# A change to a kernel

A Trainium2 kernel in raw Bass. Each change is traced through the code before it is run; then its result is given, and at the end why.

## The inputs

From the reference program:

~~~python
D_MODEL = 1024
BATCH = 1
SEQ = 256
DEPTH = 2
NORM_EPS = 1e-6
GLA_HEADS = 4
GLA_DV = D_MODEL // 8
GLA_DK = GLA_DV // 2
GLA_LOWRANK = 16
GLA_TAU = 16.0
GLA_CHUNK = 64
NSA_HEADS = 8
NSA_KV_GROUPS = 2
NSA_HEAD_DIM = D_MODEL // 16
CMP_BLOCK = 32
CMP_STRIDE = 16
CMP_HIDDEN = 4 * NSA_HEAD_DIM
SEL_BLOCK = 64
N_SELECT = 8
WINDOW = 512
Q_BLOCK = 128
D_INNER = 2 * D_MODEL
SSM_HEAD_DIM = 64
SSM_HEADS = D_INNER // SSM_HEAD_DIM
SSM_GROUPS = 4
SSM_STATE = 128
CONV_K = 4
SSM_CHUNK = 64
CONV_CH = D_INNER + 2 * SSM_GROUPS * SSM_STATE
FFN_DENSE = ((8 * D_MODEL // 3 + 127) // 128) * 128
N_EXPERTS = 8
TOP_K = 2
FFN_EXPERT = 7 * D_MODEL // 2
N_EVEN = (DEPTH + 1) // 2
N_ODD = DEPTH // 2
HYB_SPLITS = (GLA_HEADS * GLA_DK, GLA_HEADS * GLA_DK, GLA_HEADS * GLA_DV, GLA_LOWRANK, GLA_HEADS * GLA_DV,
              NSA_HEADS * NSA_HEAD_DIM, 6 * NSA_KV_GROUPS * NSA_HEAD_DIM, 3 * NSA_HEADS)
HYB_IN = sum(HYB_SPLITS)
SSM_SPLITS = (D_INNER, CONV_CH, SSM_HEADS)
def setup_inputs(seed=0):
    out = dict(first_inputs(seed))
    for name, value in second_inputs(seed + 1).items():
        if name != "x":
            out[name + "_2"] = value
    return out
def setup_inputs(seed=0):
    import zlib
    import numpy as np
    out = dict(_drawn_inputs(seed))
    spreads = {}
    factors = {'gla_gk_bias': 5.784,
     'gla_out_norm': 2.71,
     'nsa_cmp_pe': 5.432,
     'dense_mod_b': 3.024,
     'ssm_conv_b': 5.208,
     'ssm_d': 3.36,
     'moe_mod_b': 2.785,
     'norm1_g_2': 3.643,
     'ev_conv_b_2': 8.0,
     'ev_ln_g_2': 7.684,
     'ev_ln_b_2': 8.0,
     'ev_lq1_2': 6.696,
     'ev_lk1_2': 8.0,
     'ev_lq2_2': 8.0,
     'ev_lk2_2': 8.0,
     'ev_subln_g_2': 6.443,
     'od_hy_short_b_2': 8.0,
     'od_hy_b1_2': 8.0,
     'od_hy_freq1_2': 8.0,
     'od_hy_b2_2': 8.0,
     'od_hy_freq2_2': 8.0,
     'od_dn_alog_f_2': 8.0,
     'od_dn_dtb_f_2': 6.907,
     'od_dn_dtb_b_2': 3.666,
     'od_dn_norm_g_2': 8.0}
    for name, (base, spread) in spreads.items():
        noise = np.random.default_rng([zlib.crc32(name.encode()), seed]).standard_normal(out[name].shape)
        drawn = base * np.exp(spread * noise) if base else spread * noise
        out[name] = jnp.asarray(drawn.astype(out[name].dtype))
    for name, factor in factors.items():
        out[name] = (out[name] * factor).astype(out[name].dtype)
    return out
~~~

## The kernel

This version passes the check below. Parts that the changes do not touch are left out, as marked.

~~~python
from contextlib import ExitStack
import concourse.bass as bass
from concourse import mybir
import numpy as np
F32 = mybir.dt.float32
F32R = mybir.dt.float32r
U32 = mybir.dt.uint32
ALU = mybir.AluOpType
ACT = mybir.ActivationFunctionType
AX = mybir.AxisListType
MUL, ADD, SUB, MAX, MIN = ALU.mult, ALU.add, ALU.subtract, ALU.max, ALU.min
SLOT = 2048
SLOTS = 646
RING = 4
ARENA = 24300
PARTS = 3
SMALL = [
    ("c", 8), ("hyb_norm", 8), ("hyb_mod_b", 24), ("gk_bias", 2), ("gla_norm", 1), ("pe", 32),
    ("cmp_w2", 256), ("gk_up", 256), ("dense_norm", 8), ("dense_mod_b", 24), ("ssm_norm", 8),
    ("ssm_mod_b", 24), ("conv_w", 96), ("conv_b", 24), ("dt_bias", 32), ("a_log", 32), ("ssm_d", 16),
    ("gate_norm", 16), ("moe_norm", 8), ("moe_mod_b", 24), ("router", 64), ("final_norm", 8),
    ("c2", 16), ("ada_b0", 48), ("ada_b1", 48), ("norm1", 16), ("norm2", 16), ("ev_conv_w", 124),
# ... lines 23 to 26 left out
CONST = [
# ... lines 28 to 31 left out
def offsets(table):
    at, n = {}, 0
    for name, k in table:
        at[name] = (n, k)
        n += k
    return at, n
class Prog:
    def __init__(self, nc, ctx, tag):
        self.nc = nc
        self.q = {e: [] for e in "TVAGS"}
        self.n = {e: 0 for e in "TVAGS"}
        self.sem = {e: ctx.enter_context(nc.semaphore("s" + tag + "_" + e)) for e in "TVAGS"}
        self.pend = {e: [] for e in "TVAGS"}
    def last(self, names):
        return [(self.sem[e], self.n[e]) for e in names if self.n[e]]
    def op(self, e, fn, after=(), chain=True, inc=True, sem=None):
# ... lines 48 to 50 left out
        while stack:
# ... lines 52 to 54 left out
            if isinstance(a, str):
                waits += self.last(a)
            elif isinstance(a, tuple) and len(a) == 2 and isinstance(a[1], int):
                waits.append(a)
            else:
                stack += list(a)
        if chain and e in "VAG" and self.n[e]:
# ... lines 62 to 73 left out
    def when(self, e, flag, ready, sub):
        self.q[e].append((self.pend[e] + [ready], (flag, sub), None))
        self.pend[e] = []
    def barrier(self):
        for e in "TVAG":
            for o in "TVAG":
                if o != e and self.n[o]:
                    self.pend[e].append((self.sem[o], self.n[o]))
# ... lines 82 to 102 left out
def program(nc, W, CS, SM, XIN, OUT, stage=99, dbg=None):
    with ExitStack() as ctx:
        def sb(name, shape, dt=F32):
            return ctx.enter_context(nc.sbuf_tensor(name, shape, dt))
        P = Prog(nc, ctx, "")
        P2 = Prog(nc, ctx, "2")
        cur = [P]
        def op(*a, **k):
            return cur[0].op(*a, **k)
        def last(names):
            return cur[0].last(names)
        co, ncst = offsets(CONST)
# ... lines 115 to 118 left out
        XT = sb("XT", [128, 8, 512])
        HT = sb("HT", [128, 8, 512])
        SC = sb("SC", [128, 24])
        banks = [ctx.enter_context(nc.psum_tensor(f"ps{i}", [128, 512], F32)) for i in range(8)]
        def cs(name, a=0, b=None, p=(0, 128)):
            o, k = co[name]
            return cst[p[0]:p[1], o + a:o + (k if b is None else b)]
        def sm(name, a=0, b=None, p=(0, 128)):
            o, k = so[name]
            return sml[p[0]:p[1], o + a:o + (k if b is None else b)]
        class Arena:
            at, size, n, ap, ctx = 0, 0, 0, None, None
            def layout(self, size=ARENA, parts=()):
                if self.ctx is not None:
                    self.ctx.close()
                self.ctx = ExitStack()
                ctx.callback(self.ctx.close)
                self.at, self.size = 0, size
                self.n += 1
                self.ap = self.ctx.enter_context(nc.sbuf_tensor(f"AR{self.n}", [128, size], F32))
                return [self.ctx.enter_context(nc.sbuf_tensor(f"FR{self.n}_{i}", [128, k], F32R)) for i, k in enumerate(parts)]
            def get(self, size, pat=None, **kw):
                a = self.ap[:, self.at:self.at + size]
                self.at += size
                assert self.at <= self.size, self.at
                return a.rearrange(pat, **kw) if pat else a
        ar = Arena()
        def bc(ap, shape):
            return ap.broadcast_to(list(shape))
        def tt(out, a, b, o, after="", e="V", chain=True):
            return op(e, lambda g: g.tensor_tensor(out, a, b, o), after, chain)
        def stt(out, a, s, b, o0, o1, after="", chain=True):
            return op("V", lambda g: g.scalar_tensor_tensor(out=out, in0=a, scalar=s, in1=b, op0=o0, op1=o1), after, chain)
        def ts(out, a, s1, o0, s2=None, o1=None, after="", e="V", chain=True):
            if o1 is None:
                return op(e, lambda g: g.tensor_scalar(out, a, s1, None, o0), after, chain)
            return op(e, lambda g: g.tensor_scalar(out, a, s1, s2, o0, o1), after, chain)
        def vcp(out, a, after="", e="V", chain=True):
            return op(e, lambda g: g.tensor_copy(out, a), after, chain)
        def red(out, a, o, after="", neg=None):
            return op("V", lambda g: g.tensor_reduce(out, a, AX.X, o, negate=neg), after)
        def rec(out, a, after=""):
            return op("V", lambda g: g.reciprocal(out, a), after)
        def act(out, a, f, after="", bias=None, scale=1.0, accum=None, chain=True):
            kw = {"scale": scale}
            if bias is not None:
                kw["bias"] = bias
            if accum is not None:
                kw["accum_out"] = accum
            return op("A", lambda g: g.activation(out, a, f, **kw), after, chain)
        def acp(out, a, after="", chain=True):
            return act(out, a, ACT.Copy, after, chain=chain)
        def memset(out, v, after="", e="V"):
            return op(e, lambda g: g.memset(out, v), after)
        def mm(out, pairs, after="", first=True, final=True, loose=False, inc=True):
            n = len(pairs)
            tok = None
            for i, (l, r) in enumerate(pairs):
                kw = {"start": first and i == 0, "stop": final and i == n - 1}
                if loose:
                    kw["skip_group_check"] = True
                tok = op("T", lambda g, l=l, r=r, kw=kw: g.matmul(out, l, r, **kw),
                         after if i == 0 else "", inc=inc and i == n - 1)
            return tok
        ident = cs("ident")
        def tr(out, a, after="", idn=None):
            return op("T", lambda g: g.transpose(out, a, ident if idn is None else idn), after)
        class Bank:
            def __init__(self, i):
                self.ap, self.w, self.busy = banks[i], None, False
            def free(self, tok):
                self.w, self.busy = tok, False
        pool = [Bank(i) for i in range(8)]
        turn = [0]
        def take():
            for _ in range(8):
                b = pool[turn[0] % 8]
                turn[0] += 1
                if not b.busy:
                    b.busy = True
                    return b
            raise ValueError("no free bank")
        dsem = [ctx.enter_context(nc.semaphore(f"d{i}")) for i in range(RING)]
# ... lines 202 to 205 left out
        def slot(name, again=0):
            order.append((name, taken.get((name, again), 0)))
            taken[name, again] = taken.get((name, again), 0) + 1
            s = Slot()
            s.i = total[0]
            total[0] += 1
            s.ap = ring[:, s.i % RING, :]
            s.tok = (dsem[s.i % RING], 16 * (s.i // RING + 1))
            s.k8 = s.ap.rearrange("p (k c) -> p k c", k=8)
            free_at.append(None)
            loads.append(s.i)
            def release(tok, i=s.i):
                free_at[i] = tok
            s.release = release
            return s
        free_at, loads = [], []
        s_in = [ctx.enter_context(nc.semaphore(f"s_in{i}")) for i in range(4)]
        s_out = ctx.enter_context(nc.semaphore("s_out"))
        t_c, t_s, t_x, t_x2 = [(s, 16) for s in s_in]
        op("A", lambda g: g.dma_start(sml[:, :], SM), sem=(s_in[1], 16), chain=False)
        op("A", lambda g: g.dma_start(cst[:, :], CS), sem=(s_in[0], 16), chain=False)
        op("A", lambda g: g.dma_start(XT[:, :, 0:256], XIN[0].rearrange("(k p) t -> p k t", p=128)), sem=(s_in[2], 16), chain=False)
        op("A", lambda g: g.dma_start(XT[:, :, 256:512], XIN[1].rearrange("(k p) t -> p k t", p=128)), sem=(s_in[3], 16), chain=False)
# ... lines 229 to 245 left out
        def silu_cols():
            act(SC[:, 0:8], sm("c"), ACT.Silu)
            return act(SC[:, 8:24], sm("c2"), ACT.Silu)
        MODS = {n: (sb("M_" + n, [128, nt, nc_]), sb("N_" + n, [128, 2, 8, nc_])) for n, nt, nc_ in
# ... lines 250 to 253 left out
        def ada(name, bias, norms):
            M, N = MODS[name]
# ... lines 256 to 292 left out
        def background(n):
            while n and todo:
                n -= 1
                if next(todo[0][1]):
                    todo.pop(0)
        def modulation(name):
            while any(m == name for m, _ in todo):
                background(1)
            cm[0] = name
        def rstd(out, src, n, after=""):
            act(out, src, ACT.Sqrt, after, bias=eps[0:out.shape[0], :], scale=1.0 / n)
            return rec(out, out, "A")
        def norm_mod(dst, T, i, shift_at, plain=None, R=None):
            R = ar.get(512) if R is None else R
            M, N = MODS[cm[0]]
# ... lines 308 to 311 left out
            for k in range(8):
                for h in range(T // 256):
# ... lines 314 to 316 left out
                    if plain is None:
                        act(dst[:, k, c], dst[:, k, c], ACT.Identity, t, bias=M[:, shift_at + k, h:h + 1], chain=False)
        def proj(s, c0, n, out, a, b, after=""):
            return mm(out, [(s.k8[:, k, c0:c0 + n], HT[:, k, a:b]) for k in range(8)], [s.tok, after])
        def proj_tm(s, c0, n, out, t0, after=""):
            return mm(out, [(HT[:, k, t0:t0 + 128], s.k8[:, k, c0:c0 + n]) for k in range(8)], [s.tok, after])
        def residual(m, ps, gate_at, T, after):
            for h in range(T // 256):
                c = slice(h * 256, h * 256 + 256)
                t = stt(XT[:, m, c], ps[:, c], MODS[cm[0]][0][:, gate_at + m, h:h + 1], XT[:, m, c], MUL, ADD, after, chain=False)
            return t
        def down256(name, nslots, rhs, ready, gate_at, ahead=0):
            acc = [take() for _ in range(4)]
            for i in range(nslots):
                down_slot(slot(name), i, nslots, acc, rhs, ready)
                background(ahead)
            finish256(acc, gate_at)
# ... lines 334 to 346 left out
        def finish256(acc, gate_at):
            for m in range(8):
                t = residual(m, acc[m // 2].ap[:, (m % 2) * 256:(m % 2) * 256 + 256], gate_at, 256, "TA")
                if m % 2:
                    acc[m // 2].free(t)
        t_silu = silu_cols()
        for n, bias, norms in (
                ("hyb_mod", "hyb_mod_b", [sm("hyb_norm")]), ("dense_mod", "dense_mod_b", [sm("dense_norm")]),
                ("ssm_mod", "ssm_mod_b", [sm("ssm_norm")]), ("moe_mod", "moe_mod_b", [sm("moe_norm")]),
                ("ada0", "ada_b0", [sm("norm1", 0, 8), sm("norm2", 0, 8)]), ("ada1", "ada_b1", [sm("norm1", 8, 16), sm("norm2", 8, 16)])):
            todo.append((n, ada(n, sm(bias), norms)))
        def hybrid():
# ... lines 359 to 450 left out
                op("V", lambda g, k=k: g.tensor_tensor_scan(t2[:, k, :], cs("scan"), la[:, k, :], 0.0, MUL, ADD))
# ... lines 452 to 466 left out
            AT = ar.get(1024, "p (x h c) -> p x h c", x=2, h=4)
# ... lines 468 to 476 left out
            SS = ar.get(768, "p (n k v) -> p n k v", n=3, k=2)
# ... lines 478 to 501 left out
            R = ar.get(1024)
# ... lines 503 to 511 left out
            X = ar.get(960, "p (j m c) -> p j m c", j=2, m=16)
# ... lines 513 to 539 left out
            PT = [ar.get(2048, "p (h x q) -> p h x q", h=8, x=2) for _ in range(2)]
# ... lines 541 to 546 left out
            for qt in range(2):
                KT = 128 * (qt + 1)
# ... lines 549 to 609 left out
            def __init__(self, names, getslot, H, L):
                self.names, self.get = names, getslot
                self.H = H[:, :].rearrange("p (r c) -> p r c", r=PARTS)
                self.L = L[:, :].rearrange("p (r c) -> p r c", r=PARTS)
                self.made, self.used, self.freed = [], 0, []
# ... lines 615 to 623 left out
                    def release(tok, i=i):
                        self.freed[i] = tok
# ... lines 626 to 629 left out
        def split(hi, lo, a, after):
            ta = acp(hi, a, after, chain=False)
            return tt(lo, a, hi.bitcast(F32), SUB, [ta], chain=False)
        def three(l, r):
            return [(l[0], r[0]), (l[0], r[1]), (l[1], r[0])]
        def up3(s, HS, c0, out, after):
            v = [x.rearrange("p (k c) -> p k c", k=8)[:, :, c0:c0 + 128] for x in (s.hi, s.lo)]
            h = [x[:, :].rearrange("p (k t) -> p k t", k=8) for x in HS]
            return mm(out, [q for k in range(8) for q in three([x[:, k, :] for x in v], [x[:, k, :] for x in h])], [s.tok, after])
# ... lines 639 to 652 left out
        def finish():
            t = last("VAGT")
            op("S", lambda g: g.dma_start(OUT.rearrange("(k p) t -> p k t", p=128), XT[:, :, 0:256]), t, sem=(s_out, 16))
            P.pend["S"].append((s_out, 16))
# ... lines 657 to 690 left out
        def mamba():
# ... lines 692 to 694 left out
            R = ar.get(512)
# ... lines 696 to 760 left out
            E = [ar.get(384) for _ in range(4)]
# ... lines 762 to 776 left out
            def weigh(h):
                e = E[h % 4]
                tv[h] = tt(e, e, cb[:, h // 8, :], MUL, tv[h], chain=False)
            def head(h):
                e = E[h % 4]
                if h % 2 == 0:
                    yb[0] = take()
                b = yb[0]
                o = b.ap[64 * (h % 2):64 * (h % 2) + 64, 0:256]
                mm(o, [(xdt[:, 0, h, :], e[:, 0:256])], [tv[h], b.w], final=False, loose=True, inc=False)
                t = mm(o[:, 128:256], [(xdt[:, 1, h, :], e[:, 256:384])], first=False, loose=True)
                efree[h % 4] = t
                if h % 2:
                    k = h // 2
                    b.free(stt(cv[:, k, :], cv[:, k, :], sm("ssm_d", k, k + 1), b.ap[:, 0:256], MUL, ADD, "T"))
# ... lines 792 to 809 left out
        CAP = 128
        def moe():
# ... lines 812 to 822 left out
            M = ar.get(16, "p (t e) -> p t e", t=2)
# ... lines 824 to 826 left out
            SG = ar.get(256, "p (t j) -> p t j", t=2)
            Sel = ar.get(256, "p (t j) -> p t j", t=2)
            ST = [ar.get(256) for _ in range(2)]
# ... lines 830 to 879 left out
            sem2 = [ctx.enter_context(nc.semaphore(f"d2_{i}")) for i in range(2)]
            freed2 = []
            def slot2(name):
                s = Slot()
                i = held[0]
                held[0] += 1
                s.ap = ring2[:, i % 2, :]
                s.tok = (sem2[i % 2], 16 * (i // 2 + 1))
                freed2.append(None)
                def release(tok):
                    freed2[i] = tok
                s.release = release
                return s
# ... lines 893 to 947 left out
            def turn(n):
                b = take()
                for k in range(2):
                    t = tr(b.ap[:, k * 128:k * 128 + 128], hu[n % 2][:, k * 128:k * 128 + 128], [ups[n], b.w])
                trs[(n, "T")] = t
                trs[n] = split(hid[n % 3][0], hid[n % 3][1], b.ap[:, 0:256].rearrange("p (k j) -> p k j", k=2), [t, dn.get(n - 3)])
                b.free(trs[n])
# ... lines 955 to 974 left out
            def scatter(e):
                for m in range(8):
                    if m % 2 == 0:
                        b = take()
                    o = b.ap[:, (m % 2) * 256:(m % 2) * 256 + 256]
                    t = mm(o, [(Yt[e % 2][:, m * 128:m * 128 + 128], ST[e % 2])], [y_t[e], st_t[e], b.w])
                    if m % 2:
                        for q in (m - 1, m):
                            tv = residual(q, b.ap[:, (q % 2) * 256:(q % 2) * 256 + 256], 16, 256, t)
                        b.free(tv)
                sc_t[e] = t
# ... lines 986 to 999 left out
        def down512(name, rhs, gate_at):
            ss = [slot(name) for _ in range(RING)]
            for c in range(2):
                acc = [take() for _ in range(4)]
                for i, s in enumerate(ss):
                    t = down_slot(s, i, RING, acc, lambda k, c=c: rhs(k)[:, c * 256:c * 256 + 256], lambda k: "VA" if k == 0 else None)
                finish_part(acc, c, gate_at)
        def finish_part(acc, c, gate_at):
            k = slice(c * 256, c * 256 + 256)
            for m in range(8):
                ps = acc[m // 2].ap[:, (m % 2) * 256:(m % 2) * 256 + 256]
                t = stt(XT[:, m, k], ps, MODS[cm[0]][0][:, gate_at + m, c:c + 1], XT[:, m, k], MUL, ADD, "TA", chain=False)
                if m % 2:
                    acc[m // 2].free(t)
        def rms_heads(o, sq, R, n, extra):
            act(sq, o, ACT.Square, extra)
            for k in range(o.shape[1] // 512):
                b = take()
                t = mm(b.ap[:, :], [(ones, sq[:, k * 512:k * 512 + 512])], ["A", b.w])
                b.free(rstd(R[:, k * 512:k * 512 + 512], b.ap[:, :], n, t))
        def even():
# ... lines 1021 to 1023 left out
            R = ar.get(512)
            norm_mod(HT, 512, 0, 0, R=R)
            U = ar.get(4 * 2 * 286)
            Uv = U.rearrange("p (m s t) -> p m s t", m=4, s=2)
            C = ar.get(2048, "p (m t) -> p m t", m=4)
# ... lines 1029 to 1065 left out
            def convolve(n):
                for _ in range(n):
                    next(conv, None)
# ... lines 1069 to 1120 left out
            PT = [ar.get(512) for _ in range(2)]
# ... lines 1122 to 1171 left out
        def mlp(up, down, T, ahead):
# ... lines 1173 to 1177 left out
            for c in range(T // 256):
# ... lines 1179 to 1187 left out
                for r in range(n + 1):
                    if r < n:
# ... lines 1190 to 1196 left out
                        b.free(ta)
                        tv = tt(x, x, x, MUL, ta, chain=False)
                        done[r] = split(dh[:, r % 3, :, :], dl[:, r % 3, :, :], x, [tv, freed.get(r - 3)])
                    if r:
                        freed[r - 1] = down3(st.next(), r - 1, n, acc, [x[:, (r - 1) % 3, :, :] for x in (dh, dl)], done[r - 1])
                    if r % 2:
                        background(ahead)
                finish_part(acc, c, 40)
        def sine(out, a, n):
            ts(n, a, 0.15915494309189535, MUL, 12582912.0, ADD)
            ts(n, n, 12582912.0, SUB)
            for p in (6.28125, 0.0019350051879882812, 3.019916050e-07):
                stt(a, n, -p, a, MUL, ADD)
            ts(a, a, 3.1415925, MIN, -3.1415925, MAX)
            return act(out, a, ACT.Sin, "V")
        def odd():
# ... lines 1213 to 1216 left out
            R = ar.get(512)
            norm_mod(HT, 512, 0, 0, R=R)
            mark = ar.at
            raw = ar.get(12 * 258)
            rv = raw.rearrange("p (m t) -> p m t", m=12)
            cv = ar.get(3072, "p (m t) -> p m t", m=12)
            memset(rv[:, :, 0:1], 0.0)
            memset(rv[:, :, 257:258], 0.0)
            for n in range(6):
                s = slot("od_in")
                b = take()
                for h in range(2):
                    t = proj(s, h * 128, 128, b.ap[:, h * 256:h * 256 + 256], 0, 256, [b.w, "A"])
                s.release(t)
                b.free(acp(rv[:, 2 * n:2 * n + 2, 1:257], b.ap[:, :].rearrange("p (k t) -> p k t", k=2), t))
                for m in (2 * n, 2 * n + 1):
                    ts(cv[:, m, :], rv[:, m, 0:256], sm("hy_w", m, m + 1), MUL, sm("hy_b", m, m + 1), ADD, after="A")
                    for j in range(1, 3):
                        stt(cv[:, m, :], rv[:, m, j:j + 256], sm("hy_w", 12 * j + m, 12 * j + m + 1), cv[:, m, :], MUL, ADD)
            sw3, sA, sB = slot("w3"), slot("dft"), slot("dft")
            w3 = sw3.ap[0:64, :].rearrange("p (o c) -> p o c", o=4)
            D = sA.ap[:, 0:1024].rearrange("p (x f) -> p x f", x=2)
            B = sA.ap[:, 1024:2048].rearrange("p (x f) -> p x f", x=2)
            I = sB.ap[:, 0:1024].rearrange("p (j t) -> p j t", j=4)
# ... lines 1241 to 1246 left out
            U = ar.get(2048, "p (j c) -> p j c", j=4)
            F = ar.get(2048, "p (j c) -> p j c", j=4)
            tmp = ar.get(1024, "p (j c) -> p j c", j=2)
            Y = raw[:, 0:2048].rearrange("p (j c) -> p j c", j=4)
# ... lines 1251 to 1326 left out
            S = ar.get(512, "p (h v) -> p h v", h=4)
# ... lines 1328 to 1337 left out
            for n in range(4):
# ... lines 1339 to 1342 left out
                s.release(t)
                ps = b.ap[:, :].rearrange("p (k t) -> p k t", k=2)
                if n < 2:
                    b.free(act(gs[:, 2 * n:2 * n + 2, :], ps, ACT.Silu, t))
                else:
                    m = 2 * (n - 2)
                    b.free(acp(rq[:, m:m + 2, 2:258], ps, [t, "V"]))
                    for m in (m, m + 1):
                        ts(qT[:, m, :], rq[:, m, 0:256], sm("dn_w", m, m + 1), MUL, after="A")
                        for j in range(1, 5):
                            stt(qT[:, m, :], rq[:, m, j:j + 256], sm("dn_w", 12 * j + m, 12 * j + m + 1), qT[:, m, :], MUL, ADD)
            for n in range(4):
                s = slot("od_in")
                for h in range(2):
                    m = 2 * n + h
                    b = take()
                    t = proj(s, h * 128, 128, b.ap[:, :], 0, 512, b.w)
                    b.free(acp(rkv[:, m, :, 2:258], b.ap[:, :].rearrange("p (s t) -> p s t", s=2), [t, "V"]))
                    ts(kv[:, m, :, :], rkv[:, m, :, 0:256], sm("dn_w", 4 + m, 5 + m), MUL, after="A")
                    for j in range(1, 5):
                        stt(kv[:, m, :, :], rkv[:, m, :, j:j + 256], sm("dn_w", 12 * j + 4 + m, 12 * j + 5 + m), kv[:, m, :, :], MUL, ADD)
                s.release(t)
            s = slot("od_in")
            b = take()
            for x in range(4):
                t = proj_tm(s, 0, 16, b.ap[:, 16 * x:16 * x + 16], x * 128, b.w)
            s.release(t)
            ps = b.ap[:, 0:64].rearrange("p (x h) -> p x h", x=4)
            act(beta, ps[:, :, 0:8], ACT.Sigmoid, t)
            b.free(tt(g, ps[:, :, 8:16], bc(sm("dn_dtb").unsqueeze(1), (128, 4, 8)), ADD, "TA"))
            act(ea, sm("dn_alog"), ACT.Exp)
            softplus(g, t1, osum[:, 0, 0:32].rearrange("p (x h) -> p x h", x=4), osum[:, 0, 32:64].rearrange("p (x h) -> p x h", x=4))
            stt(g, g, -1.0, bc(ea.unsqueeze(1), (128, 4, 8)), MUL, MUL, "A")
            act(qT, qT, ACT.Silu, "V")
            act(kv.rearrange("p m s t -> p m (s t)"), kv.rearrange("p m s t -> p m (s t)"), ACT.Silu)
            P.barrier()
            ar.at = mark2
# ... lines 1380 to 1394 left out
            for i in range(8):
                x = i % 4
                b = take()
                for h in range(4):
                    src = (kT[:, h, x * 128:x * 128 + 128] if i < 4 else
                           kv[:, 4 + h, x // 2, (x % 2) * 128:(x % 2) * 128 + 128])
                    t = tr(b.ap[:, h * 128:h * 128 + 128], src, ["VA", b.w])
                b.free(acp((ktm if i < 4 else vtm)[:, x, :], b.ap[:, :], t))
            P.barrier()
            ar.at = mark2
            big = [ar.get(2048) for _ in range(5)]
            v4 = lambda r: r.rearrange("p (x h c) -> p x h c", x=4, h=4)
            L, X, XI, Cm, A1 = [v4(r) for r in big]
            fl4 = lambda r: r.rearrange("p (x c) -> p x c", x=4)
            atT = ar.get(1024, "p (x h c) -> p x h c", x=2, h=4)
            qd = XT[:, 0:4, 256:512]
            vn = kv[:, 4:6, :, :].rearrange("p m s t -> p (m s t)")
            vn = [vn[:, 0:512], vn[:, 512:1024]]
            sp = kv[:, 6:8, :, :].rearrange("p m s t -> p (m s t)")
            egb = sp[:, 0:512]
            dT = sp[:, 512:1024]
            def h4(r):
                return r.rearrange("p (h c) -> p h c", h=4)
            for d in range(2):
                mI = cs("bdc") if d == 0 else cs("bdr")
                lv = cs("lvf") if d == 0 else cs("lvb")
                hs = slice(4 * d, 4 * d + 4)
                b = take()
                for x in range(4):
                    mm(b.ap[:, 4 * x:4 * x + 4], [(mI, g[:, x, hs])], ["V", b.w])
                    t = mm(b.ap[:, 16 + 4 * x:20 + 4 * x], [(cs("cones"), g[:, x, hs])])
                vcp(gc, b.ap[:, 0:16], [t, "A"])
                b.free(vcp(gl, b.ap[:, 16:32]))
                ts(ngc, gc, -1.0, MUL)
                tt(gl, gl, gc, SUB)
                act(kds, gl, ACT.Exp, "V")
                act(egc, gc, ACT.Exp)
                for x in range(4):
                    xs = slice(x * 128, x * 128 + 128)
                    b = take()
                    for h in range(4):
                        t = mm(b.ap[:, h * 128:h * 128 + 128], [(bc(g[:, x, 4 * d + h:4 * d + h + 1], (128, 128)), mI)], [b.w])
                    for h in range(4):
                        c = 4 * x + h
                        ps = b.ap[:, h * 128:h * 128 + 128]
                        ts(L[:, x, h, :], ps, ngc[:, c:c + 1], ADD, 0.0, MAX, after=[t])
                        if x < 2:
                            ts(h4(dT)[:, h, :], ps, ngc[:, c:c + 1], ADD, 0.0, MIN, after="A")
                    b.free(act(egb, b.ap[:, :], ACT.Exp, "V"))
                    for n in range(2):
                        e = 64 * n + (63 if d == 0 else 0)
                        vcp(ecol[:, x, :, n], h4(egb)[:, :, e], "AT")
                    act(L[:, x, :, :], L[:, x, :, :], ACT.Exp, "V", scale=-1.0)
                    b = take()
                    for h in range(4):
                        t = mm(b.ap[:, h * 128:h * 128 + 128], [(kT[:, h, xs], kT[:, h, xs])], ["V", b.w])
                    b.free(tt(L[:, x, :, :], L[:, x, :, :], h4(b.ap[:, :]), MUL, [t, "A"]))
                    tt(L[:, x, :, :], L[:, x, :, :], bc(beta[:, x, hs].unsqueeze(2), (128, 4, 128)), MUL)
                    if x < 2:
                        tt(qd[:, :, xs], qT[:, :, xs], h4(egb), MUL)
                        act(dT, dT, ACT.Exp, "V")
                        b = take()
                        for h in range(4):
                            t = mm(b.ap[:, h * 128:h * 128 + 128], [(kT[:, h, xs], qT[:, h, xs])], [b.w])
                        b.free(tt(atT[:, x, :, :], h4(dT), h4(b.ap[:, :]), MUL, [t, "A"]))
                        tt(atT[:, x, :, :], atT[:, x, :, :], bc(mI.unsqueeze(1), (128, 4, 128)), MUL)
                idb = bc(ident.unsqueeze(1), (128, 16, 128))
                vcp(X.rearrange("p x h c -> p (x h) c"), idb, "TG")
                vcp(XI.rearrange("p x h c -> p (x h) c"), idb)
                tX = [last("V")] * 4
                tA = [None] * 4
                for lvl in range(6):
                    msk = bc(lv[:, lvl * 128:lvl * 128 + 128].unsqueeze(1), (128, 4, 128))
                    for x in range(4):
                        tg = tt(Cm[:, x, :, :], L[:, x, :, :], msk, MUL, [tX[x], "T" if lvl == 0 and x == 0 else None], e="G")
                        b = take()
                        for h in range(4):
# ... lines 1472 to 1474 left out
                    for x in range(4):
# ... lines 1476 to 1478 left out
                        for h in range(4):
                            t2 = mm(b2.ap[:, h * 128:h * 128 + 128], [(X[:, x, h, :], A1[:, x, h, :])], [b2.w])
                        t = tt(X[:, x, :, :], X[:, x, :, :], h4(b.ap[:, :]), SUB, [t2])
                        b.free(t)
                        tX[x] = tt(XI[:, x, :, :], XI[:, x, :, :], h4(b2.ap[:, :]), SUB, [t2])
                        b2.free(tX[x])
                P.barrier()
                vb, kb = A1, Cm
                Uu, WT, kd = fl4(big[0]), v4(big[1]), fl4(big[2])
                h512 = lambda r, x: r[:, x, :].rearrange("p (h c) -> p h c", h=4)
                bb = gl
                tt(bb.rearrange("p (x h) -> p x h", x=4), beta[:, :, hs], egc.rearrange("p (x h) -> p x h", x=4), MUL)
                for x in range(4):
                    tt(vb[:, x, :, :], h512(vtm, x), bc(beta[:, x, hs].unsqueeze(2), (128, 4, 128)), MUL)
                    tt(kb[:, x, :, :], h512(ktm, x), bc(bb[:, 4 * x:4 * x + 4].unsqueeze(2), (128, 4, 128)), MUL)
                for x in range(4):
                    b = take()
                    for h in range(4):
                        t = mm(b.ap[:, h * 128:h * 128 + 128], [(XI[:, x, h, :], vb[:, x, h, :])], ["V", b.w])
                    b.free(acp(Uu[:, x, :], b.ap[:, :], t))
                    b = take()
                    for h in range(4):
                        t = mm(b.ap[:, h * 128:h * 128 + 128], [(kb[:, x, h, :], XI[:, x, h, :])], ["V", b.w])
                    b.free(acp(WT[:, x, :, :], h4(b.ap[:, :]), t))
                for x in range(4):
                    tt(h512(kd, x), h512(ktm, x), bc(kds[:, 4 * x:4 * x + 4].unsqueeze(2), (128, 4, 128)), MUL, "T")
                order = [(x, n) for x in (2, 3, 0, 1) for n in (0, 1)]
                if d:
                    order = [(x, n) for x in (3, 2, 1, 0) for n in (1, 0)]
                for i, (x, n) in enumerate(order):
                    r = slice(64 * n, 64 * n + 64)
                    v = vn[i % 2]
                    if i:
                        b = take()
                        for h in range(4):
                            t = mm(b.ap[r, h * 128:h * 128 + 128], [(WT[:, x, h, 64 * n:64 * n + 64], S[:, h, :])], ["VA", b.w])
                        b.free(tt(v[r, :], Uu[r, x, :], b.ap[r, :], SUB, [t, "A"]))
                    else:
                        vcp(v[r, :], Uu[r, x, :], "AT")
                    if x < 2:
                        b = take()
                        c0 = x * 128 + 64 * n
                        for h in range(4):
                            o = b.ap[:, h * 64:h * 64 + 64]
                            t = mm(o, [(S[:, h, :], qd[:, h, c0:c0 + 64])], ["V", b.w], final=False)
                            t = mm(o, [(v[r, h * 128:h * 128 + 128], atT[r, x, h, 64 * n:64 * n + 64])], first=False)
                        ov = osum[:, :, c0:c0 + 64]
                        ps = b.ap[:, 0:256].rearrange("p (h c) -> p h c", h=4)
                        b.free(acp(ov, ps, t) if d == 0 else tt(ov, ov, ps, ADD, [t, "A"]))
                    if i < 7:
                        b = take()
                        for h in range(4):
                            t = mm(b.ap[:, h * 128:h * 128 + 128], [(kd[r, x, h * 128:h * 128 + 128], v[r, h * 128:h * 128 + 128])], ["V", b.w])
                        if i:
                            tt(S, S, bc(ecol[:, x, :, n].unsqueeze(2), (128, 4, 128)), MUL, "T")
                            b.free(tt(S, S, h4(b.ap[:, :]), ADD, t))
                        else:
                            b.free(vcp(S, h4(b.ap[:, :]), t))
                P.barrier()
            of = osum.rearrange("p m t -> p (m t)")
            sq, Rw = big[0][:, 0:1024], big[1][:, 0:1024]
            rms_heads(of, sq, Rw, 128, "TV")
            stt(of, of, sm("dn_norm"), Rw, MUL, MUL, "A")
            tt(of, of, gs.rearrange("p m t -> p (m t)"), MUL)
            if stage == 98:
                for k in range(4):
                    vcp(XT[:, k, 0:256], zH[:, k, :], "A")
                    vcp(XT[:, 4 + k, 0:256], osum[:, k, :], "A")
                return
            down256("od_out", 4, lambda k: (zH if k < 4 else osum)[:, k % 4, :], lambda k: "VA" if k == 0 else None, 16)
        def norm_out(g):
            P.barrier()
            ar.layout()
            norm_mod(XT, 256, 0, 0, plain=g)
# ... lines 1553 to 1559 left out
        assert all(t is not None for t in free_at)
# ... lines 1561 to 1580 left out
            def _(g):
                P.play("T", g)
            @block.vector
            def _(g):
                P.play("V", g)
            @block.scalar
            def _(g):
                P.play("A", g)
            @block.gpsimd
            def _(g):
                P.play("G", g)
# ... lines 1592 to 1637 left out
def dft():
# ... lines 1639 to 1644 left out
    D = np.concatenate([np.cos(th), -sn], 1)
    D[:, 256] = alt
    B = np.concatenate([np.cos(th), sn], 1)
    B[:, 256] = alt
    B[0, :] = 0.0
    I = np.concatenate([2 * np.cos(th), -2 * sn], 1) / 512
    I[:, 0] = 1.0 / 512
    I[:, 256] = alt / 512
    I = I.T
# ... lines 1654 to 1662 left out
    def vec(a):
        return np.asarray(a).reshape(-1, 128).T
    def rows(a):
        a = np.asarray(a)
        z = np.zeros((128, a.shape[1]), f)
        z[:a.shape[0]] = a
        return z
    def wide(a):
        return np.broadcast_to(np.asarray(a).reshape(1, -1), (128, np.asarray(a).size))
# ... lines 1672 to 1702 left out
def weights(x):
    g = {k: np.asarray(v) for k, v in x.items()}
    def up(w, a=0, b=None):
        w = w[:, a:b]
        n = -(-w.shape[1] // 256) * 256
        if n != w.shape[1]:
            w = np.concatenate([w, np.zeros((w.shape[0], n - w.shape[1]), np.float32)], 1)
        return w.reshape(8, 128, n // 256, 256).transpose(2, 1, 0, 3).reshape(n // 256, 128, SLOT)
    def down(w):
        return w.reshape(-1, 2, 128, 1024).transpose(0, 2, 1, 3).reshape(-1, 128, SLOT)
# ... lines 1713 to 1719 left out
    F, X = 2816, 3584
# ... lines 1721 to 1736 left out
def kernel(**inputs):
# ... lines 1738 to 1746 left out
    args = [nc.dram_tensor(n, (SLOTS, 128, SLOT) if a is None else a.shape, F32, kind="ExternalInput").ap() for n, a in arrays.items()]
    args.append(nc.dram_tensor("out", (1024, 256), F32, kind="ExternalOutput").ap())
# ... lines 1749 to 1755 left out
~~~

## The check

Each version is built for the chip and then run in the instruction-level simulator with its race detector on. The run must end, and the outputs must be finite and agree with the reference within bounds. A version can fail by a data race, a semaphore race, a deadlock, NaN or inf, wrong values, a read of memory that it has not written, or a refusal by the build. The simulator fills memory that was never written with NaN and refuses most reads of bytes that still belong to an earlier tile.

## Change 1, to the kernel above

~~~diff
--- before.py
+++ after.py
@@ -1202,6 +1202,16 @@
                     if r % 2:
                         background(ahead)
                 finish_part(acc, c, 40)
+        def conv2(dst, src, w, bias, n, after):
+            at = [last("V")] * 2
+            for j in range(n):
+                for i in range(2):
+                    if j == 0 and bias is not None:
+                        at[i] = ts(dst(i), src(i, j), w(i, j), MUL, bias(i), ADD, after=[at[i], after], chain=False)
+                    elif j == 0:
+                        at[i] = ts(dst(i), src(i, j), w(i, j), MUL, after=[at[i], after], chain=False)
+                    else:
+                        at[i] = stt(dst(i), src(i, j), w(i, j), dst(i), MUL, ADD, at[i], chain=False)
         def sine(out, a, n):
             ts(n, a, 0.15915494309189535, MUL, 12582912.0, ADD)
             ts(n, n, 12582912.0, SUB)
@@ -1229,10 +1239,9 @@
                     t = proj(s, h * 128, 128, b.ap[:, h * 256:h * 256 + 256], 0, 256, [b.w, "A"])
                 s.release(t)
                 b.free(acp(rv[:, 2 * n:2 * n + 2, 1:257], b.ap[:, :].rearrange("p (k t) -> p k t", k=2), t))
-                for m in (2 * n, 2 * n + 1):
-                    ts(cv[:, m, :], rv[:, m, 0:256], sm("hy_w", m, m + 1), MUL, sm("hy_b", m, m + 1), ADD, after="A")
-                    for j in range(1, 3):
-                        stt(cv[:, m, :], rv[:, m, j:j + 256], sm("hy_w", 12 * j + m, 12 * j + m + 1), cv[:, m, :], MUL, ADD)
+                m = 2 * n
+                conv2(lambda i: cv[:, m + i, :], lambda i, j: rv[:, m + i, j:j + 256], lambda i, j: sm("hy_w", 12 * j + m + i, 12 * j + m + i + 1),
+                      lambda i: sm("hy_b", m + i, m + i + 1), 3, last("A"))
             sw3, sA, sB = slot("w3"), slot("dft"), slot("dft")
             w3 = sw3.ap[0:64, :].rearrange("p (o c) -> p o c", o=4)
             D = sA.ap[:, 0:1024].rearrange("p (x f) -> p x f", x=2)
@@ -1347,10 +1356,8 @@
                 else:
                     m = 2 * (n - 2)
                     b.free(acp(rq[:, m:m + 2, 2:258], ps, [t, "V"]))
-                    for m in (m, m + 1):
-                        ts(qT[:, m, :], rq[:, m, 0:256], sm("dn_w", m, m + 1), MUL, after="A")
-                        for j in range(1, 5):
-                            stt(qT[:, m, :], rq[:, m, j:j + 256], sm("dn_w", 12 * j + m, 12 * j + m + 1), qT[:, m, :], MUL, ADD)
+                    conv2(lambda i: qT[:, m + i, :], lambda i, j: rq[:, m + i, j:j + 256],
+                          lambda i, j: sm("dn_w", 12 * j + m + i, 12 * j + m + i + 1), None, 5, last("A"))
             for n in range(4):
                 s = slot("od_in")
                 for h in range(2):
@@ -1358,10 +1365,10 @@
                     b = take()
                     t = proj(s, h * 128, 128, b.ap[:, :], 0, 512, b.w)
                     b.free(acp(rkv[:, m, :, 2:258], b.ap[:, :].rearrange("p (s t) -> p s t", s=2), [t, "V"]))
-                    ts(kv[:, m, :, :], rkv[:, m, :, 0:256], sm("dn_w", 4 + m, 5 + m), MUL, after="A")
-                    for j in range(1, 5):
-                        stt(kv[:, m, :, :], rkv[:, m, :, j:j + 256], sm("dn_w", 12 * j + 4 + m, 12 * j + 5 + m), kv[:, m, :, :], MUL, ADD)
                 s.release(t)
+                m = 2 * n
+                conv2(lambda i: kv[:, m + i, :, :], lambda i, j: rkv[:, m + i, :, j:j + 256],
+                      lambda i, j: sm("dn_w", 12 * j + 4 + m + i, 12 * j + 5 + m + i), None, 5, last("A"))
             s = slot("od_in")
             b = take()
             for x in range(4):
@@ -1411,8 +1418,9 @@
             vn = kv[:, 4:6, :, :].rearrange("p m s t -> p (m s t)")
             vn = [vn[:, 0:512], vn[:, 512:1024]]
             sp = kv[:, 6:8, :, :].rearrange("p m s t -> p (m s t)")
-            egb = sp[:, 0:512]
-            dT = sp[:, 512:1024]
+            egb = [sp[:, 0:512], sp[:, 512:1024]]
+            dT = [ar.get(512) for _ in range(2)]
+            S2 = [S, ar.get(512, "p (h v) -> p h v", h=4)]
             def h4(r):
                 return r.rearrange("p (h c) -> p h c", h=4)
             for d in range(2):
@@ -1429,35 +1437,50 @@
                 tt(gl, gl, gc, SUB)
                 act(kds, gl, ACT.Exp, "V")
                 act(egc, gc, ACT.Exp)
-                for x in range(4):
-                    xs = slice(x * 128, x * 128 + 128)
+                start = last("VA")
+                e_t, l_t, d_t, q_t = {}, {}, {}, {}
+                def gates(x):
                     b = take()
                     for h in range(4):
-                        t = mm(b.ap[:, h * 128:h * 128 + 128], [(bc(g[:, x, 4 * d + h:4 * d + h + 1], (128, 128)), mI)], [b.w])
+                        t = mm(b.ap[:, h * 128:h * 128 + 128], [(bc(g[:, x, 4 * d + h:4 * d + h + 1], (128, 128)), mI)], [b.w, start])
+                    e_t[x] = act(egb[x % 2], b.ap[:, :], ACT.Exp, [t, start, q_t.get(x - 2)], chain=False)
                     for h in range(4):
                         c = 4 * x + h
-                        ps = b.ap[:, h * 128:h * 128 + 128]
-                        ts(L[:, x, h, :], ps, ngc[:, c:c + 1], ADD, 0.0, MAX, after=[t])
-                        if x < 2:
-                            ts(h4(dT)[:, h, :], ps, ngc[:, c:c + 1], ADD, 0.0, MIN, after="A")
-                    b.free(act(egb, b.ap[:, :], ACT.Exp, "V"))
+                        tv = ts(L[:, x, h, :], b.ap[:, h * 128:h * 128 + 128], ngc[:, c:c + 1], ADD, 0.0, MAX, after=[e_t[x], start], chain=False)
+                    l_t[x] = act(L[:, x, :, :], L[:, x, :, :], ACT.Exp, tv, scale=-1.0, chain=False)
+                    if x < 2:
+                        for h in range(4):
+                            c = 4 * x + h
+                            tv = ts(h4(dT[x])[:, h, :], b.ap[:, h * 128:h * 128 + 128], ngc[:, c:c + 1], ADD, 0.0, MIN, after=[e_t[x], start], chain=False)
+                        d_t[x] = act(dT[x], dT[x], ACT.Exp, tv, chain=False)
+                    b.free([tv, e_t[x]])
+                def pairs(x):
+                    xs = slice(x * 128, x * 128 + 128)
                     for n in range(2):
                         e = 64 * n + (63 if d == 0 else 0)
-                        vcp(ecol[:, x, :, n], h4(egb)[:, :, e], "AT")
-                    act(L[:, x, :, :], L[:, x, :, :], ACT.Exp, "V", scale=-1.0)
+                        tv = vcp(ecol[:, x, :, n], h4(egb[x % 2])[:, :, e], [e_t[x], start], chain=False)
+                    if x < 2:
+                        tv = tt(qd[:, :, xs], qT[:, :, xs], h4(egb[x % 2]), MUL, [e_t[x], start], chain=False)
+                    q_t[x] = tv
                     b = take()
                     for h in range(4):
-                        t = mm(b.ap[:, h * 128:h * 128 + 128], [(kT[:, h, xs], kT[:, h, xs])], ["V", b.w])
-                    b.free(tt(L[:, x, :, :], L[:, x, :, :], h4(b.ap[:, :]), MUL, [t, "A"]))
-                    tt(L[:, x, :, :], L[:, x, :, :], bc(beta[:, x, hs].unsqueeze(2), (128, 4, 128)), MUL)
+                        t = mm(b.ap[:, h * 128:h * 128 + 128], [(kT[:, h, xs], kT[:, h, xs])], [b.w])
+                    tv = tt(L[:, x, :, :], L[:, x, :, :], h4(b.ap[:, :]), MUL, [t, l_t[x]], chain=False)
+                    b.free(tv)
                     if x < 2:
-                        tt(qd[:, :, xs], qT[:, :, xs], h4(egb), MUL)
-                        act(dT, dT, ACT.Exp, "V")
                         b = take()
                         for h in range(4):
                             t = mm(b.ap[:, h * 128:h * 128 + 128], [(kT[:, h, xs], qT[:, h, xs])], [b.w])
-                        b.free(tt(atT[:, x, :, :], h4(dT), h4(b.ap[:, :]), MUL, [t, "A"]))
-                        tt(atT[:, x, :, :], atT[:, x, :, :], bc(mI.unsqueeze(1), (128, 4, 128)), MUL)
+                        t2 = tt(atT[:, x, :, :], h4(dT[x]), h4(b.ap[:, :]), MUL, [t, d_t[x]], chain=False)
+                        b.free(t2)
+                    tt(L[:, x, :, :], L[:, x, :, :], bc(beta[:, x, hs].unsqueeze(2), (128, 4, 128)), MUL, tv, chain=False)
+                    if x < 2:
+                        tt(atT[:, x, :, :], atT[:, x, :, :], bc(mI.unsqueeze(1), (128, 4, 128)), MUL, t2, chain=False)
+                gates(0)
+                for x in range(4):
+                    if x < 3:
+                        gates(x + 1)
+                    pairs(x)
                 idb = bc(ident.unsqueeze(1), (128, 16, 128))
                 vcp(X.rearrange("p x h c -> p (x h) c"), idb, "TG")
                 vcp(XI.rearrange("p x h c -> p (x h) c"), idb)
@@ -1487,10 +1510,10 @@
                 Uu, WT, kd = fl4(big[0]), v4(big[1]), fl4(big[2])
                 h512 = lambda r, x: r[:, x, :].rearrange("p (h c) -> p h c", h=4)
                 bb = gl
-                tt(bb.rearrange("p (x h) -> p x h", x=4), beta[:, :, hs], egc.rearrange("p (x h) -> p x h", x=4), MUL)
+                t_bb = tt(bb.rearrange("p (x h) -> p x h", x=4), beta[:, :, hs], egc.rearrange("p (x h) -> p x h", x=4), MUL)
                 for x in range(4):
                     tt(vb[:, x, :, :], h512(vtm, x), bc(beta[:, x, hs].unsqueeze(2), (128, 4, 128)), MUL)
-                    tt(kb[:, x, :, :], h512(ktm, x), bc(bb[:, 4 * x:4 * x + 4].unsqueeze(2), (128, 4, 128)), MUL)
+                    tk = tt(kb[:, x, :, :], h512(ktm, x), bc(bb[:, 4 * x:4 * x + 4].unsqueeze(2), (128, 4, 128)), MUL, t_bb, e="G")
                 for x in range(4):
                     b = take()
                     for h in range(4):
@@ -1498,42 +1521,49 @@
                     b.free(acp(Uu[:, x, :], b.ap[:, :], t))
                     b = take()
                     for h in range(4):
-                        t = mm(b.ap[:, h * 128:h * 128 + 128], [(kb[:, x, h, :], XI[:, x, h, :])], ["V", b.w])
+                        t = mm(b.ap[:, h * 128:h * 128 + 128], [(kb[:, x, h, :], XI[:, x, h, :])], [tk, b.w])
                     b.free(acp(WT[:, x, :, :], h4(b.ap[:, :]), t))
                 for x in range(4):
-                    tt(h512(kd, x), h512(ktm, x), bc(kds[:, 4 * x:4 * x + 4].unsqueeze(2), (128, 4, 128)), MUL, "T")
+                    tkd = tt(h512(kd, x), h512(ktm, x), bc(kds[:, 4 * x:4 * x + 4].unsqueeze(2), (128, 4, 128)), MUL, "T", e="G")
                 order = [(x, n) for x in (2, 3, 0, 1) for n in (0, 1)]
                 if d:
                     order = [(x, n) for x in (3, 2, 1, 0) for n in (1, 0)]
+                t_s, t_v, t_o = last("VA"), [None, None], [None, None]
                 for i, (x, n) in enumerate(order):
                     r = slice(64 * n, 64 * n + 64)
                     v = vn[i % 2]
+                    Sa, Sb = S2[i % 2], S2[(i + 1) % 2]
                     if i:
                         b = take()
                         for h in range(4):
-                            t = mm(b.ap[r, h * 128:h * 128 + 128], [(WT[:, x, h, 64 * n:64 * n + 64], S[:, h, :])], ["VA", b.w])
-                        b.free(tt(v[r, :], Uu[r, x, :], b.ap[r, :], SUB, [t, "A"]))
+                            t = mm(b.ap[r, h * 128:h * 128 + 128], [(WT[:, x, h, 64 * n:64 * n + 64], Sa[:, h, :])], [t_s, b.w])
+                        tv = tt(v[r, :], Uu[r, x, :], b.ap[r, :], SUB, [t, t_o[i % 2]], chain=False)
+                        b.free(tv)
                     else:
-                        vcp(v[r, :], Uu[r, x, :], "AT")
+                        tv = vcp(v[r, :], Uu[r, x, :], ["T", t_s])
+                    if i < 7:
+                        b2 = take()
+                        for h in range(4):
+                            t = mm(b2.ap[:, h * 128:h * 128 + 128], [(kd[r, x, h * 128:h * 128 + 128], v[r, h * 128:h * 128 + 128])], [tv, tkd, b2.w])
+                        if i:
+                            t1_ = tt(Sb, Sa, bc(ecol[:, x, :, n].unsqueeze(2), (128, 4, 128)), MUL, [t_s, t_o[(i + 1) % 2]], chain=False)
+                            t_n = tt(Sb, Sb, h4(b2.ap[:, :]), ADD, [t, t1_], chain=False)
+                        else:
+                            t_n = vcp(Sb, h4(b2.ap[:, :]), t)
+                        b2.free(t_n)
+                        t_o[i % 2] = t
                     if x < 2:
                         b = take()
                         c0 = x * 128 + 64 * n
                         for h in range(4):
                             o = b.ap[:, h * 64:h * 64 + 64]
-                            t = mm(o, [(S[:, h, :], qd[:, h, c0:c0 + 64])], ["V", b.w], final=False)
+                            t = mm(o, [(Sa[:, h, :], qd[:, h, c0:c0 + 64])], [t_s, tv, b.w], final=False)
                             t = mm(o, [(v[r, h * 128:h * 128 + 128], atT[r, x, h, 64 * n:64 * n + 64])], first=False)
+                        t_o[i % 2] = t
                         ov = osum[:, :, c0:c0 + 64]
                         ps = b.ap[:, 0:256].rearrange("p (h c) -> p h c", h=4)
-                        b.free(acp(ov, ps, t) if d == 0 else tt(ov, ov, ps, ADD, [t, "A"]))
-                    if i < 7:
-                        b = take()
-                        for h in range(4):
-                            t = mm(b.ap[:, h * 128:h * 128 + 128], [(kd[r, x, h * 128:h * 128 + 128], v[r, h * 128:h * 128 + 128])], ["V", b.w])
-                        if i:
-                            tt(S, S, bc(ecol[:, x, :, n].unsqueeze(2), (128, 4, 128)), MUL, "T")
-                            b.free(tt(S, S, h4(b.ap[:, :]), ADD, t))
-                        else:
-                            b.free(vcp(S, h4(b.ap[:, :]), t))
+                        b.free(acp(ov, ps, t) if d == 0 else tt(ov, ov, ps, ADD, [t, "A"], chain=False))
+                    t_s = t_n
                 P.barrier()
             of = osum.rearrange("p m t -> p (m t)")
             sq, Rw = big[0][:, 0:1024], big[1][:, 0:1024]
~~~

### Trace

1. The diff, hunk by hunk.
   - `conv2` is new: two interleaved V chains over `dst(0)` and `dst(1)`.
   - `cv`, `qT` and `kv` now use it. Sources are `rv`, `rq` and `rkv`; weights are `hy_w` and `dn_w`.
   - `egb` becomes the two halves of `sp`. `dT` becomes two arena tiles of 512, and `S2` adds one tile of 512.
   - The per-`x` loop is split into `gates(x)` and `pairs(x)`, skewed by one, with explicit tokens in place of chaining.
   - `kb` and `kd` move from V to G, with tokens `tk` and `tkd`.
   - The recurrence alternates `Sa`/`Sb`, does the state update before the output, and uses tokens `t_s`, `t_o`, `tv`, `t_n`.

2. `conv2`. For `cv`, n=0: m=0, and the acp on A writes rows 0 and 1 of `rv`. The first `ts` of each row waits `[at[i], after]`, that is last V and last A. Last V covers the `memset` of columns 0 and 257. For j=1, `src(0,1)` is `rv[:,0,1:257]`, weight column 12+0, and it waits `at[0]`, the previous write of the same row. For j=2 it is columns 2:258, weight 24. Row 1 uses m+1, bias `m+1`. At n=5, m=10 and the last weight column is 24+10+1=35, as before. The lambdas read `m`, but `dst(i)` and the others are evaluated inside `conv2` before `m` changes.

3. `kv`: is the first half's acp covered, now that both rows are convolved after the h loop? `last("A")` is taken after the second acp, so it covers both. For n=3, m=6: rows 6 and 7, last weight columns 48+4+7=59, equal to the old `12*j+4+m` at m=7. The later `act(qT, qT, ACT.Silu, "V")` waits the last V count, past both chains.

4. Space. Added: 2·512 + 512 = 1536 words on top of `big` (10240) and `atT` (1024). `mark2`, and the homes of `zH`, `ktm`, `vtm`, `gs`, `osum`, are in left-out lines, so the total cannot be formed. `ktm` and `vtm` survive `ar.at = mark2`, so they do not lie above it. The known tiles R 512, S 512, `osum`, `gs`, `qT` at 1024 each and `kv` 4096 make about 7700. With 12800 that leaves near 3800 of 24300 for the rest. This stays an open risk, not a finding.

5. `gates`, first trip x=0. `start = last("VA")` covers `ngc`, `gl`, `kds`, `egc`. The matmuls fill a bank, then `e_t[0]` on A writes `egb[0]` after `[t, start, None]`. Do V and A read that bank together, which the Trainium skill's PSUM page calls a collision? V's `ts` waits `e_t[x]`, so no. The act on `L` waits the fourth `ts`, and only SBUF is touched by A while V reads the bank for `dT[x]`. `d_t[0]` waits the last of these. `b.free([tv, e_t[x]])` carries both readers, and `op` unpacks nested lists with `stack += list(a)`.

6. Reuse of `egb`: the order is gates 0, gates 1, pairs 0, gates 2, pairs 1, gates 3, pairs 2, pairs 3. Gates 2 rewrites `egb[0]` after `q_t[0]`, the `qd` multiply, issued behind the two `ecol` copies on the same V counter. Gates 3 waits `q_t[1]`. For x ≥ 2 there is no later rewrite until the next d, behind `P.barrier()`. `dT[0]` and `dT[1]` each have one writer per d.

7. `pairs`. The kT·kT matmul lost its `"V"` wait. What did that protect? `kT` was complete before the barrier preceding `big`, and the bank is covered by `b.w`. The result multiply waits `[t, l_t[x]]`, the A exponential of `L`. The beta multiply waits `tv`. The `atT` multiply waits `t` and `d_t[x]`, and the mask multiply waits `t2`. In this function `t2` is assigned under the same `x < 2` that reads it. `ecol`, `qd` and `atT` written for d=1 meet T and V readers of d=0 only across the barrier.

8. After the skew, `vcp(X…)` is chained on V and waits T and G. `tX = [last("V")] * 4` lies behind all `L` writes, so the G multiply into `Cm` reads finished data. The old contents of `X` and `XI` (`WT`, and `kd` now written by G) are behind the barrier, which lists G among its engines.

9. `kb` on G: `Cm` is SBUF, fp32, as are `ktm` and `bb`; none is PSUM, which GpSimd cannot touch. The same tensor_tensor multiply with a broadcast operand already runs there for `msk`. It waits `t_bb`; `ktm` comes from A before a barrier. G's old work on `Cm` is ordered by its chain, and T's reads by the barrier. The `WT` matmul waits `tk`, the x=3 token, with the chain on G putting all four behind it. Its other operand `XI` is V data behind the barrier.

10. `kd` on G overwrites `big[2]`, which is `XI`. Its `"T"` is taken after the last `WT` matmul, so all `XI` readers are finished. Readers of `kd` wait `tkd` as well as `tv`. `gl` and `kds` are rewritten in d=1 only after the barrier, which makes V and A wait for G.

11. Recurrence, d=0, i=0 (x=2, n=0): `tv` copies `Uu` to `vn[0]` after T and `t_s` (V and A). The `kd` product goes to b2, then `t_n` writes `S2[1]`; `S2[0]` is not read. At i=1, Sa=S2[1] is initialised; the `WT` product waits `t_s`. T reaches A's `WT` through `tv` at i=0, which waited A. Next `t1_` writes `S2[0]` from `S2[1]`, and `t_n` adds after `[t, t1_]`. No unwritten state is read.

12. Middle trip i=4 (x=0, n=0): Sa=S2[0], Sb=S2[1], v=vn[0]. `tv` waits `t_o[0]`, from i=2's `kd` product, the last reader of `vn[0]`. Then `t1_` waits `t_o[1]` of i=3, whose `kd` product follows the `WT` product that read `S2[1]`. The output reads `S2[0]` and `vn[0]`, and `t_o[0]` is raised to its token. At i=5, Sb=S2[0] waits exactly that token. So does the early update overwrite the state needed by the output? It writes the other buffer, hence not.

13. Last trip i=7: Sa=S2[1], written at i=6; `t_s` is i=6's `t_n`. No b2 is taken; the output waits `[t_s, tv, b.w]`. `t_n` still exists for `t_s = t_n`. In d=1 the order has x<2 at i=4..7 too, and `tt(ov, ov, ps…)` waits t and A; each slice is touched once per d. Then `rms_heads` waits `"TV"`.

14. Banks: at most b and b2 are held at once, each freed with its last reader. Within the output bank, each head's pair finishes before the next start flag clears bits, so the cleared bits concern no open group. All waits name earlier-issued operations, so no cycle arises from the printed lines.

15. Weighing: no unordered access was found. The riskiest new access is the state update writing `Sb` before the output matmul of its own trip; it is closed by `[t_s, t_o[(i + 1) % 2]]` and the swap of `Sa` and `Sb`. The one thing not provable here is arena room for 1536 more words, which would show as the assertion in `get`. The forecast is a pass.

Verdict before the run: it passes the check (chance of passing: 85 in 100).

### Result

The version passed the check.

## Why change 1 passed

A near version failed with a data race:

~~~text
PsumBankConflict: PSUM bank conflict (core 0): Activation READ(ps3) and the earlier DVE READ(ps3) both use PSUM bank 3, partitions 0-31, and nothing orders them: the earlier instruction is DVE instruction #3124 and engine Activation is only synchronized with DVE instructions through #3116.
[cut]
~~~

From that version to this one:

~~~diff
--- before.py
+++ after.py
@@ -1447,10 +1447,10 @@
                     for h in range(4):
                         c = 4 * x + h
-                        tv = ts(L[:, x, h, :], b.ap[:, h * 128:h * 128 + 128], ngc[:, c:c + 1], ADD, 0.0, MAX, after=[t, start], chain=False)
+                        tv = ts(L[:, x, h, :], b.ap[:, h * 128:h * 128 + 128], ngc[:, c:c + 1], ADD, 0.0, MAX, after=[e_t[x], start], chain=False)
                     l_t[x] = act(L[:, x, :, :], L[:, x, :, :], ACT.Exp, tv, scale=-1.0, chain=False)
                     if x < 2:
                         for h in range(4):
                             c = 4 * x + h
-                            tv = ts(h4(dT[x])[:, h, :], b.ap[:, h * 128:h * 128 + 128], ngc[:, c:c + 1], ADD, 0.0, MIN, after=[t, start], chain=False)
+                            tv = ts(h4(dT[x])[:, h, :], b.ap[:, h * 128:h * 128 + 128], ngc[:, c:c + 1], ADD, 0.0, MIN, after=[e_t[x], start], chain=False)
                         d_t[x] = act(dT[x], dT[x], ACT.Exp, tv, chain=False)
                     b.free([tv, e_t[x]])
~~~

The easiest place to break was `gates(x)`, where ScalarE and VectorE read one PSUM bank. `act(egb[x % 2], b.ap[:, :], ACT.Exp, ...)` reads the whole bank, and the `ts` calls read its four quarters. With `chain=False`, nothing but tokens orders them.

Here every `ts` carries `after=[e_t[x], start]`, so VectorE starts only after the exponential completes. `b.free([tv, e_t[x]])` holds the bank for both readers. The old code had the reverse order: the exponential waited `"V"`.

The near version had `after=[t, start]` on both `ts` lines. Both engines then waited for the matmul and for work issued before it, but neither waited for the other's read of the bank, and the message reports Activation READ against DVE READ on `ps3`, bank 3. Activation was synchronized through #3116 and the DVE read is #3124. The gap of eight likely matches the four MAX and four MIN `ts` of one trip with `x < 2`; the message does not name the source lines.

The rule comes from the message and from the Trainium skill's page on PSUM: two engines on one bank and quadrant collide, reads against reads included, measured on trn2. This version was not run on a chip.

The trace in hindsight. The forecast was right, and step 5 decided it: it asked whether V and A read the bank together and closed it with the `ts` wait on `e_t[x]`.

Step 4 is false in "make about 7700": 512 + 512 + 3·1024 + 4096 is 8192, so 24300 − 12800 − 8192 leaves 3308, not "near 3800". It rested on left-out lines; the pass settles that the arena has room.

Step 6 is false in "each have one writer per d": four `ts` and one in-place `act` write each `dT[x]`, ordered by `tv`.

Steps 11 to 13 recount correctly for `S2`, `vn` and `t_o`.

To carry over. When chained waits are replaced by tokens around one PSUM bank, check that ScalarE and VectorE readers of that bank are ordered against each other, not only after the matmul, and that the bank's release covers both, by both tokens or by the later reader's, which waited for the other.
